# A change to a kernel

A Trainium2 kernel in raw Bass. Each change is traced through the code before it is run; then its result is given, and at the end why.

## The inputs

From the reference program:

~~~python
D_MODEL = 1024
BATCH = 1
SEQ = 1024
DEPTH = 1
DEC_BATCH = 8
DEC_SEQ = 1
PAST_LEN = 256
PAGE_SIZE = 128
HEAD_DIM = 64
DIL_PAIRS = ((128, 1), (512, 4), (2048, 16))
N_DIL = 3
H_G = D_MODEL // 256
N_A_HEADS = N_DIL * H_G
H_B = D_MODEL // 128
A_W = N_A_HEADS * HEAD_DIM
B_W = H_B * HEAD_DIM
N_IN = 3 * A_W + 3 * B_W + 2 * D_MODEL
BLK = 128
Q_BLK = 128
ALIBI_MAX = 8.0
SB_BIAS_INIT = -6.0
N_GROUPS = 4
E_PER = 8
N_EXPERTS = N_GROUPS * E_PER
TOP_K = 2
D_EXPERT = D_MODEL // 2
PLE_DIM = 256
EPS = 1e-6
kernel_name = 'dilated_stickbreak_hmoe_decoder_step'
_drawn_inputs = setup_inputs
def setup_inputs(seed: int = 0) -> dict:
    key = jax.random.key(seed)
    ks = iter(jax.random.split(key, 40))
    nrm = lambda shape, scale: jax.random.normal(next(ks), shape, jnp.float32) * scale
    gain = lambda shape: 1.0 + nrm(shape, 0.02)
    n_pages = PAST_LEN // PAGE_SIZE
    used = DEC_BATCH * n_pages
    n_pool = used + max(1, used // 4)
    page_table = jax.random.permutation(next(ks), n_pool)[:used].reshape(DEC_BATCH, n_pages).astype(jnp.int32)
    return {
        'x_prompt': nrm((BATCH, SEQ, D_MODEL), 1.0),
        'x_sample': nrm((DEC_BATCH, DEC_SEQ, D_MODEL), 1.0),
        'cache_win1': nrm((DEPTH, DEC_BATCH, min(DIL_PAIRS[0][0], PAST_LEN), 2, H_G, HEAD_DIM), 1.0),
        'cache_win2': nrm((DEPTH, DEC_BATCH, min(DIL_PAIRS[1][0], PAST_LEN), 2, H_G, HEAD_DIM), 1.0),
        'cache_win3': nrm((DEPTH, DEC_BATCH, min(DIL_PAIRS[2][0], PAST_LEN), 2, H_G, HEAD_DIM), 1.0),
        'cache_sb': nrm((DEPTH, n_pool, PAGE_SIZE, 2, H_B, HEAD_DIM), 1.0),
        'page_table': page_table,
        'p_prompt': nrm((DEPTH, BATCH, SEQ, PLE_DIM), 1.0),
        'p_sample': nrm((DEPTH, DEC_BATCH, DEC_SEQ, PLE_DIM), 1.0),
        'g_mix': gain((DEPTH, D_MODEL)),
        'w_in': nrm((DEPTH, D_MODEL, N_IN), D_MODEL ** -0.5),
        'w_oa': nrm((DEPTH, H_G * HEAD_DIM, D_MODEL), (H_G * HEAD_DIM) ** -0.5),
        'w_ob': nrm((DEPTH, B_W, D_MODEL), B_W ** -0.5),
        'b_sb': SB_BIAS_INIT + nrm((DEPTH, H_B), 0.5),
        'w_out': nrm((DEPTH, D_MODEL, D_MODEL), D_MODEL ** -0.5),
        'g_moe': gain((DEPTH, D_MODEL)),
        'w_rg': nrm((DEPTH, D_MODEL, N_GROUPS), D_MODEL ** -0.5),
        'b_rg': nrm((DEPTH, N_GROUPS), 0.01),
        'w_re': nrm((DEPTH, D_MODEL, N_GROUPS * E_PER), D_MODEL ** -0.5),
        'b_re': nrm((DEPTH, N_GROUPS * E_PER), 0.01),
        'w_up': nrm((DEPTH, N_EXPERTS, D_MODEL, D_EXPERT), D_MODEL ** -0.5),
        'w_gate': nrm((DEPTH, N_EXPERTS, D_MODEL, D_EXPERT), D_MODEL ** -0.5),
        'w_down': nrm((DEPTH, N_EXPERTS, D_EXPERT, D_MODEL), D_EXPERT ** -0.5),
        'g_ple': gain((DEPTH, D_MODEL)),
        'w_pg': nrm((DEPTH, D_MODEL, D_MODEL), D_MODEL ** -0.5),
        'w_pp': nrm((DEPTH, PLE_DIM, D_MODEL), PLE_DIM ** -0.5),
        'g_final': gain((D_MODEL,)),
    }
def setup_inputs(seed=0):
    import zlib
    import numpy as np
    out = dict(_drawn_inputs(seed))
    spreads = {}
    factors = {'g_mix': 2.838,
     'b_sb': 2.972,
     'b_rg': 24.183,
     'b_re': 13.815,
     'g_ple': 59.159,
     'g_final': 7.838,
     'cache_sb': 8.0,
     'g_moe': 3.97}
    for name, (base, spread) in spreads.items():
        noise = np.random.default_rng([zlib.crc32(name.encode()), seed]).standard_normal(out[name].shape)
        drawn = base * np.exp(spread * noise) if base else spread * noise
        out[name] = __import__('jax').numpy.asarray(drawn.astype(out[name].dtype))
    for name, factor in factors.items():
        out[name] = (out[name] * factor).astype(out[name].dtype)
    return out
~~~

## The kernel

This version passes the check below. Parts that the changes do not touch are left out, as marked.

~~~python
from contextlib import ExitStack
import concourse.bass as bass
from concourse import mybir
F32 = mybir.dt.float32
F32R = mybir.dt.float32r
I32 = mybir.dt.int32
ALU = mybir.AluOpType
ACT = mybir.ActivationFunctionType
AX = mybir.AxisListType.X
P = 128
D = 1024
KD = D // P
SEQ = 1024
DEC = 8
NT = SEQ + DEC
QT = SEQ // P
TT = QT + 1
# ... lines 18 to 26 left out
NSPLIT = 3
# ... lines 28 to 30 left out
NG, EPG = 4, 8
NE = NG * EPG
NR = NG + NE
# ... lines 34 to 56 left out
def clear(pool, ids):
    low = ids[0]
    for a, b in zip(ids, ids[1:] + [None]):
        if b != a + 1:
            pool.sem_clear(range(low, a + 1))
            low = b
def rows(t):
    return P if t < QT else DEC
def products(pe, out, w_high, w_low, m_high, m_low, first, last):
    pe.matmul(out, w_low, m_high, start=first, stop=False)
    pe.matmul(out, w_high, m_low, start=False, stop=False)
    return pe.matmul(out, w_high, m_high, start=False, stop=last)
class Ahead:
    def __init__(self, g, hold, sem):
        flat2 = g["u2"][:, :, :].rearrange("p t d -> p (t d)")
        u = g["u"][:, :, :].rearrange("p k n -> p (k n)")
        GW = H_G * HD
# ... lines 74 to 95 left out
    def own_row(self, eng, dst, own_at, x, done_sem):
        at = self.N1 + self.N2 + x
# ... lines 98 to 109 left out
def norm_and_project(nc, g, x_of):
    ctx = ExitStack()
    with ctx:
        sb = lambda n, s, d=F32: ctx.enter_context(nc.sbuf_tensor(n, s, d))
        sem = lambda n: ctx.enter_context(nc.semaphore(n))
# ... lines 115 to 122 left out
        wide = [ctx.enter_context(nc.psum_tensor(f"p_acc{j}", [P, 512], F32)) for j in range(4)]
        last_slice = [turn_ps[1][:, 4 * b:4 * b + 4, :].rearrange("p k n -> p (k n)") for b in range(2)]
        acc = [wide[0], wide[1], last_slice[0], wide[2], wide[3], last_slice[1]]
# ... lines 126 to 130 left out
        acc_full, zc_full, tail_full, tail_read, tp_full, zk_full, wh_full, wl_full, uh_full, ul_full = map(sem, (
# ... lines 132 to 134 left out
        R = 4
        flat_u = g["u"][:, :, :].rearrange("p k n -> p (k n)")
        xt = [flat_u[:, n * D:(n + 1) * D] for n in range(R)]
# ... lines 138 to 140 left out
        x_in = [sem(f"n_x_in{j}") for j in range(R)]
# ... lines 142 to 152 left out
        GROUPS = [(0, 4), (4, 4)]
# ... lines 154 to 328 left out
        def _(dve):
# ... lines 330 to 348 left out
            def low(t):
                r, at = rows(t), slice(t * P, t * P + rows(t))
                dve.wait_ge(uh_full, t + 1)
                dve.tensor_tensor(ul[:, :, at], turn_ps[t % 2][:, :, 0:r], uh[:, :, at], ALU.subtract).then_inc(ul_full, 1)
# ... lines 353 to 385 left out
        def _(pool):
# ... lines 387 to 392 left out
            def step(it, shift, kept):
                for b in range(2):
                    at = bass.ds((it * 2 + (b + shift)) * P, P)
# ... lines 396 to 418 left out
def window_rows(g):
    ztok = g["ztok"]
    GW = H_G * HD
# ... lines 422 to 430 left out
def stick_and_gates(nc, g, c0):
    ctx = ExitStack()
    with ctx:
        sb = lambda n, s, d=F32: ctx.enter_context(nc.sbuf_tensor(n, s, d))
        sem = lambda n: ctx.enter_context(nc.semaphore(n))
        ps = lambda n, s: ctx.enter_context(nc.psum_tensor(n, s, F32))
        ORDER = (7, 0, 6, 1, 5, 2, 4, 3)
        PAIRS = H_B // 2
# ... lines 439 to 459 left out
        S = ps("s_S", [P, 2, HALF])
        tp = [ps(f"s_tp{j}", [P, 512]) for j in range(2)]
        O = [ps(f"s_O{j}", [P, 512]) for j in range(2)]
        acc = [ps(f"s_g_acc{j}", [P, 512]) for j in range(2)]
# ... lines 464 to 471 left out
        gwh_full, gwl_full, acc_full, gate_full = map(sem, ("s_wh_full", "s_wl_full", "s_acc_full", "s_gate_full"))
# ... lines 473 to 536 left out
        def _(pe):
# ... lines 538 to 566 left out
            def gates(m0, m1):
                for m in range(m0, m1):
# ... lines 569 to 574 left out
                    kk, part = divmod(x, 3)
# ... lines 576 to 691 left out
def dilated(nc, g):
    ctx = ExitStack()
    with ctx:
        sb = lambda n, s, d=F32: ctx.enter_context(nc.sbuf_tensor("d_" + n, s, d))
        sem = lambda n: ctx.enter_context(nc.semaphore("d_" + n))
        ps = lambda n, s: ctx.enter_context(nc.psum_tensor("d_" + n, s, F32))
        PAIRS = H_G // 2
        STRIDE = DIL[1][1]
        UNITS = 2 * QT
        TOTAL = PAIRS * UNITS
# ... lines 702 to 728 left out
        at = lambda lag: {score_step(a) + lag: a for a in range(TOTAL)}
# ... lines 730 to 762 left out
        acc = sb("acc", [P, PAIRS, SEQ])
# ... lines 764 to 775 left out
        S = [[ps(f"S{n}{b}", [P, 512]) for b in range(2)] for n in range(2)]
# ... lines 777 to 994 left out
        def _(act):
# ... lines 996 to 1026 left out
            for s in range(LAST):
                if s in evict_at:
                    keep(evict_at[s])
                if s in at_evict and place(at_evict[s])[1] < QT:
# ... lines 1031 to 1033 left out
                    act.activation(acc[:, p_, queries(u)], O[:, 0:P], ACT.Copy).then_inc(oa_read, 1)
                if s in at_turn:
# ... lines 1036 to 1039 left out
                    act.activation(pT[:, a % 2, 1, 0:n], tp[1][:, 0:n], ACT.Copy).then_inc(pT_full[1], 1)
# ... lines 1041 to 1051 left out
        def _(dve):
            dve.wait_ge(drawn, 1)
            for x in range(N_DIL):
                if x < 2:
                    dve.tensor_scalar(md[:, x, :], dist[:, :], -8.0 * DIL[x][1], None, ALU.mult).then_inc(bias_step, 1)
                else:
# ... lines 1058 to 1061 left out
                    dve.scalar_tensor_tensor(out=md[:, x, :], in0=dist[:, :], scalar=-8.0 * STRIDE, in1=off[:, x, :],
                                             op0=ALU.mult, op1=ALU.add).then_inc(bias_step, 1)
# ... lines 1064 to 1069 left out
            for s in range(LAST):
# ... lines 1071 to 1080 left out
                if s in at_evict and place(at_evict[s])[1] >= QT:
# ... lines 1082 to 1086 left out
                    dve.tensor_tensor(t, t, O[:, 0:P], ALU.add).then_inc(ob_read, 1)
# ... lines 1088 to 1115 left out
                if s in at_sum:
                    p_ = at_sum[s]
                    dve.wait_ge(sum_full, p_ + 1)
                    dve.tensor_tensor(total[:, p_, :, :], den[:, p_, 0, :, :], sum_ps, ALU.add).then_inc(total_step, 1)
# ... lines 1120 to 1125 left out
                if s in at_done:
# ... lines 1127 to 1129 left out
                    dve.tensor_tensor(oaT[:, p_, 0:SEQ], acc[:, p_, :], inv[:, p_, :], ALU.mult).then_inc(fin, 1)
def decode_and_gates(nc, g, chunks):
    ctx = ExitStack()
    with ctx:
        sb = lambda n, s, d=F32: ctx.enter_context(nc.sbuf_tensor(n, s, d))
        sem = lambda n: ctx.enter_context(nc.semaphore(n))
        ps = lambda n, s: ctx.enter_context(nc.psum_tensor(n, s, F32))
        GW = H_G * HD
# ... lines 1138 to 1143 left out
        GROUPS = chunks * NSPLIT
# ... lines 1145 to 1153 left out
        BANK = 512
# ... lines 1155 to 1179 left out
        acc = [ps(f"g_acc{j}", [P, 512]) for j in range(3)]
# ... lines 1181 to 1198 left out
        gwh_full, gwl_full, acc_full, gate_full = map(sem, ("g_wh_full", "g_wl_full", "g_acc_full", "g_gate_full"))
# ... lines 1200 to 1203 left out
        def _(sp):
# ... lines 1205 to 1212 left out
            sp.wait_ge(es_full, DEC * PG)
            for b in range(2):
                sp.wait_ge(g["pool_dma"][b], ROWS_OUT)
            sp.dma_start(o["q"][:, :], g["zT"][3 * CA, :, 0:SEQ]).then_inc(o["qkv_in"][0], 16)
            sp.dma_start(o["k"][:, :], g["zT"][3 * CA + CB, :, 0:SEQ]).then_inc(o["qkv_in"][0], 16)
# ... lines 1218 to 1222 left out
        def _(pool):
# ... lines 1224 to 1253 left out
            for j in range(QUADS):
                then(pool.affine_select(out=by_head(d_mask, H_G), in_=by_head(d_mask, H_G), compare_op=ALU.not_equal, fill=1.0,
                                        base=-(QUAD + H_G) * j, pattern=[[-QUADS * H_G, DEC // QUADS], [-1, H_G], [0, HD]],
                                        channel_multiplier=1))
            d_pick_v = d_pick.rearrange("p (x j) -> p x j", j=QUADS)
            rows_of = [[-QUADS * H_G, DEC // QUADS], [-(QUAD + H_G), QUADS]]
# ... lines 1260 to 1279 left out
        def _(dve):
# ... lines 1281 to 1285 left out
            def cut(c):
                dve.wait_ge(gwh_full, c + 1)
                dve.tensor_tensor(gwl[:, c % 2, :, :], gw[c % 2], gwh[:, c % 2, :, :],
                                  ALU.subtract).then_inc(gwl_full, 1)
            def dilated_scores(x):
# ... lines 1291 to 1293 left out
                dve.tensor_reduce(s[:, x, :], K[:, x, :, :].rearrange("p b (h d) -> p (b h) d", d=HD), AX,
                                  ALU.add).then_inc(scored, 1)
# ... lines 1296 to 1299 left out
                dve.scalar_tensor_tensor(out=sv, in0=sv, scalar=SCALE,
                                         in1=bias[:, x, :].unsqueeze(1).to_broadcast([P, DEC, H_G]),
                                         op0=ALU.mult, op1=ALU.subtract).then_inc(s_full, 1)
# ... lines 1303 to 1322 left out
            def stick_scores(b):
# ... lines 1324 to 1329 left out
                for x in range(PG):
                    dve.tensor_reduce(es[:, x, b, :], PK[:, b, x, :].rearrange("p (h d) -> p h d", d=HD), AX,
                                      ALU.add).then_inc(es_full, 1)
            def stick_chain():
# ... lines 1334 to 1338 left out
                then(dve.tensor_tensor_scan(cum[:, ::-1], ew[:, ::-1], er[:, ::-1], 0.0, ALU.add, ALU.add))
                dve.tensor_tensor(z, z, cum, ALU.subtract).then_inc(al_full, 1)
            cut(0)
            for n in range(STEPS):
# ... lines 1343 to 1354 left out
                if n == D_VALUES + 2:
                    outputs(oaT[:, :, SEQ:NT], oT_ps, oT_full)
# ... lines 1357 to 1365 left out
                if n == S_VALUES + 2:
                    outputs(obT[:, :, SEQ:NT], eoT_ps, eoT_full)
        @block.scalar
        def _(act):
            def load_gate(c):
                act.dma_start(gw[c % 2], win_v[:, :, QKV + c * P:QKV + (c + 1) * P]).then_inc(gw_in[c % 2], 16)
            def cut(c):
                act.wait_ge(gw_in[c % 2], 16 * (c // 2 + 1))
                need(act, acc_full, (c - 1) * NSPLIT)
                act.activation(gwh[:, c % 2, :, :], gw[c % 2], ACT.Copy).then_inc(gwh_full, 1)
# ... lines 1376 to 1378 left out
            def evict(grp):
# ... lines 1380 to 1385 left out
                act.wait_ge(acc_full, grp + 1)
                act.activation(gate[:, c % 2, x * NS:(x + 1) * NS], acc[grp % 3][:, 0:NS], ACT.Copy).then_inc(gate_full, 1)
# ... lines 1388 to 1391 left out
            act.dma_start(Qs[:, :, :], ztok[SEQ:NT, 3 * A_W:3 * A_W + B_W].unsqueeze(0)
                          .broadcast_to([P, DEC, B_W])).then_inc(eq_in, 16)
            act.preload_act_table_set("natural_log_exp_and_others")
            for b in range(DEC):
                act.dma_start(e_bias[b * H_B:(b + 1) * H_B, :], g["b_sb"].rearrange("a (h x) -> (a h) x", x=1))\
                    .then_inc(ebias_in, 16)
            for n in range(STEPS):
# ... lines 1399 to 1404 left out
                if n == S_SCORES_T:
                    act.wait_ge(esT_full, 1)
                    act.wait_ge(ebias_in, 16 * DEC)
# ... lines 1408 to 1415 left out
                if n < GROUPS:
                    evict(n)
        @block.tensor
        def _(pe):
            def gates(grp, between):
# ... lines 1421 to 1424 left out
                for kk in range(KD):
                    last = products(pe, acc[grp % 3][:, 0:NS], gwh[:, c % 2, kk, :], gwl[:, c % 2, kk, :], uh[:, kk, t],
                                    ul[:, kk, t], kk == 0, kk == KD - 1)
                    if kk == KD - 1:
                        last.then_inc(acc_full, 1)
# ... lines 1430 to 1448 left out
            def dilated_outputs():
                pe.wait_ge(d_own_full, 1)
                for c in range(2):
                    for half in range(2):
                        at = half * GW + c * P
                        last = pe.matmul(oT_ps[:, c, :], d_own[:, at:at + P], d_pick, start=(half == 0), stop=(half == 1),
# ... lines 1455 to 1463 left out
            for n in range(STEPS):
# ... lines 1465 to 1477 left out
                if n == S_SCORES_T:
                    pe.wait_ge(es_full, DEC * PG)
# ... lines 1480 to 1487 left out
                if n == S_VALUES:
                    pe.wait_ge(aT_read, 1)
                    pe.wait_ge(ev_in, 16 * DEC * PG)
# ... lines 1491 to 1494 left out
                if n < GROUPS:
                    laid = {D_VALUES: dilated_values, S_VALUES: stick_values}
                    gates(n, laid.get(n))
def merge_and_residual(nc, g, x_of):
    ctx = ExitStack()
    with ctx:
        sb = lambda n, s, d=F32: ctx.enter_context(nc.sbuf_tensor(n, s, d))
# ... lines 1502 to 1514 stand in the diff
            inside[t] = list(range(n_groups, n_groups + len(PLACES.get(t, ()))))
            n_groups += len(inside[t])
# ... lines 1517 to 1522 stand in the diff
        raw = flat2[:, 0:RAW * D].rearrange("p (k n) -> p k n", k=RAW)
        u2 = flat2[:, 0:2 * D].rearrange("p (b n) -> p b n", b=2)
        u2T = flat2[:, 2 * D:3 * D].rearrange("p (k n) -> p k n", k=KD)
        gm = flat2[:, 3 * D:4 * D]
        OA, SPARE = CB * NT, (CB + 2) * NT
        sq = flat2[:, OA:OA + D]
        near = sb("r_near", [P, 2 * 3 * BANK + D])
        slot = [near[:, 0:3 * BANK], near[:, 3 * BANK:6 * BANK], flat2[:, SPARE:SPARE + 3 * BANK]]
        xt = [flat2[:, OA + D:OA + 2 * D], near[:, 6 * BANK:6 * BANK + D], flat2[:, SPARE + 3 * BANK:SPARE + 3 * BANK + D]]
        wo = [xt[1], xt[2]]
        wr = sb("r_wr", [P, KD, NR])
        br = sb("r_br", [P, NR])
        st = sb("r_st", [P, 3, TT])
        acc = [ps(f"r_acc{j}", [P, D]) for j in range(2)]
        tp = ps("r_tp", [P, KD // 2, P])
        lg = ps("r_lg", [P, 64])
# ... lines 1539 to 1542 left out
        x_in, h_out = ([sem(f"r_{n}{j}") for j in range(XT)] for n in ("x_in", "h_out"))
        oh_full, ol_full, woh_full, wol_full, sig_full, full, pa_full, pb_full, summed, mh_full, ml_full = map(sem, (
            "m_oh_full", "m_ol_full", "m_wh_full", "m_wl_full", "m_sig_full", "m_full", "m_pa_full", "m_pb_full", "m_summed",
            "m_mh_full", "m_ml_full"))
        wh_full, wl_full, small_in, acc_full, h_full, ssq, mean, root, inv, u2_full, tp_full, u2T_full, lg_full, lg_read, cleared = \
            map(sem, ("r_wh_full", "r_wl_full", "r_small_in", "r_acc_full", "r_h_full", "r_ssq", "r_mean", "r_root", "r_inv",
                      "r_u2_full", "r_tp_full", "r_u2T_full", "r_lg_full", "r_lg_read", "r_cleared"))
        moved = [g["pool_dma"][2], g["pool_dma"][3]]
        logit, oaT, gT, ybT, ident = g["logit"], g["oaT"], g["gT"], g["ybT"], g["ident"]
        kp = lambda t: g[t].rearrange("a (k p) n -> p (a k) n", p=P)
        desc, thr, me, zero, real, ones, tri, ident_of, column, past = (g["t_const"][n] for n in (
            "desc", "thr", "me", "zero", "real", "ones", "tri", "ident_of", "column", "past"))
        const, NTHR = g["t_const_set"], NB + 1
        block = ctx.enter_context(nc.Block())
        def part(j, x):
            _, _, q, _, n = GROUPS[j]
# ... lines 1559 to 1568 stand in the diff
                _, c, q, t0, n = GROUPS[j]
                need(sp, ml_full, j - SLOTS_ + 1)
                for x, src in enumerate((gT[c:c + q, :, t0:t0 + n], gT[KD + c:KD + c + q, :, t0:t0 + n], ybT[c:c + q, :, t0:t0 + n])):
                    sp.dma_start(split(part(j, x), j), src.rearrange("c p n -> p c n")).then_inc(g_in[j % SLOTS_], 16)
            def load_out(k):
                need(sp, wl_full, k - RAW + 1)
                sp.dma_start(raw[:, k % RAW, :], kp("w_out")[:, k, :]).then_inc(w_in[k % RAW], 16)
            def load_x(t):
# ... lines 1577 to 1583 stand in the diff
            load_out(0)
            load_out(1)
            load_gates(1)
            load_out(2)
            load_out(3)
            sp.wait_ge(ol_full, KA)
            load_x(0)
            for k in range(RAW, KD):
                load_out(k)
            load_gates(2)
            sp.dma_start(wr[:, :, 0:NG], kp("w_rg")).then_inc(small_in, 16)
            sp.dma_start(wr[:, :, NG:NR], kp("w_re")).then_inc(small_in, 16)
            sp.dma_start(br[:, 0:NG], g["b_rg"].broadcast_to([P, NG])).then_inc(small_in, 16)
            sp.dma_start(br[:, NG:NR], g["b_re"].broadcast_to([P, NE])).then_inc(small_in, 16)
            sp.wait_ge(wl_full, KD)
            sp.dma_start(gm, g["g_moe"].broadcast_to([P, D])).then_inc(small_in, 16)
            sp.wait_ge(wol_full, KA)
            for t in range(1, XT):
                load_x(t)
            for t in range(TT):
                for j in inside[t]:
                    if j + 1 < len(GROUPS):
                        load_gates(j + 1)
                if t >= 1 and t + XT - 1 < TT:
                    load_x(t + XT - 1)
            sp.wait_ge(g["kept"], 16 * len(window_rows(g)))
        @block.tensor
        def _(pe):
            def group(j):
                _, c, q, t0, n = GROUPS[j]
                need(pe, pa_full, j - 1)
                if j == 0:
                    pe.wait_ge(ol_full, KA)
                    pe.wait_ge(wol_full, KA)
                for i in range(q):
                    cols = slice((c + i) * P, (c + i + 1) * P)
                    for k in range(KA):
                        last = products(pe, bank[j % 2][:, i * n:(i + 1) * n], woh[:, k, cols], wol[:, k, cols],
# ... lines 1622 to 1628 stand in the diff
                for k in range(KD // 2):
                    at = (half * KD // 2 + k) * P
# ... lines 1631 to 1637 stand in the diff
                need(pe, lg_read, v)
                for k in range(KD):
                    last = pe.matmul(lg[0:r, 0:NR], u2T[:, k, 0:r], wr[:, k, :], start=(k == 0), stop=(k == KD - 1))
                last.then_inc(lg_full, 1)
# ... lines 1642 to 1648 stand in the diff
                    if t == 0:
# ... lines 1650 to 1656 stand in the diff
                    if k in PLACES.get(t, ()):
                        group(inside[t][PLACES[t].index(k)])
                    if k == 1 and t >= 2:
                        logits(t - 2)
                    if k == 5 and t >= 1:
                        turn(t - 1, 0)
# ... lines 1663 to 1669 left out
        def _(act):
            def opened(j):
                act.wait_ge(g_in[j % SLOTS_], 48 * (j // SLOTS_ + 1))
                _, _, q, _, n = GROUPS[j]
                two = slot[j % SLOTS_][:, 0:2 * BANK].rearrange("p (x n) -> p x n", x=2)[:, :, 0:q * n]
# ... lines 1675 to 1700 stand in the diff
                act.activation(oh[:, k, :], oaT[:, k, :], ACT.Copy).then_inc(oh_full, 1)
            opened(0)
            high_out(0)
            high_out(1)
            opened(1)
            high_out(2)
            high(0)
            high_out(3)
            high(1)
            for k in range(4, KD):
                high_out(k)
            opened(OPENING)
            for t in range(TT + 1):
                if t >= 1:
                    square(t - 1)
                for n, j in enumerate(inside.get(t, ())):
                    if j + 1 < len(GROUPS):
                        opened(j + 1)
                    high(j)
                    if n == 0 and t >= 1:
                        norm_root(t - 1)
# ... lines 1722 to 1725 left out
            for j in range(XT):
                act.wait_ge(h_out[j], 16 * len(range(j, TT, XT)))
        @block.vector
        def _(dve):
            def gated(j):
                _, _, q, _, n = GROUPS[j]
                dve.wait_ge(sig_full, j + 1)
                dve.tensor_tensor(part(j, 1), part(j, 1), part(j, 2), ALU.mult).then_inc(pb_full, 1)
                dve.wait_ge(full, j + 1)
                dve.tensor_tensor(part(j, 0), part(j, 0), bank[j % 2][:, 0:q * n], ALU.mult).then_inc(pa_full, 1)
                dve.wait_ge(pa_full, j + 1)
                dve.wait_ge(pb_full, j + 1)
# ... lines 1738 to 1758 stand in the diff
                if t == 0:
                    dve.wait_ge(small_in, 16 * 5)
                need(dve, tp_full, 2 * (t - 1))
                need(dve, moved[t % 2], 16 * (t // 2))
# ... lines 1763 to 1777 stand in the diff
                dve.wait_ge(oh_full, k + 1)
                dve.tensor_tensor(ol[:, k, :], oaT[:, k, :], oh[:, k, :], ALU.subtract).then_inc(ol_full, 1)
            low_out(0)
            low_out(1)
            gated(0)
            low_out(2)
            low(0)
            gated(1)
            low_out(3)
            low(1)
            for k in range(4, KD):
                low_out(k)
            dve.wait_ge(cleared, 1)
            for t in range(TT + 2):
                if 1 <= t <= TT:
                    added(t - 1)
                for n, j in enumerate(inside.get(t, ())):
                    gated(j)
                    if n == 0 and t >= 1:
                        norm_mean(t - 1)
                    low(j)
                    if n == 0 and t >= 1:
# ... lines 1800 to 1808 left out
        def _(pool):
            clear(pool, g["past_sems"])
            pool.memset(logit[:, QT, :], 0.0).then_inc(cleared, 1)
# ... lines 1812 to 1822 left out
            then(pool.affine_select(out=real[:, QT:TT], in_=real[:, QT:TT], compare_op=ALU.is_ge, fill=0.0,
                                    base=DEC - 1, pattern=[[0, 1]], channel_multiplier=-1))
# ... lines 1825 to 1831 left out
def route(nc, g, p_all, p_last):
    ctx = ExitStack()
    with ctx:
        sb = lambda n, s, d=F32: ctx.enter_context(nc.sbuf_tensor("t_" + n, s, d))
        sem = lambda n: ctx.enter_context(nc.semaphore("t_" + n))
# ... lines 1837 to 1857 left out
        flat2 = g["u2"][:, :, :].rearrange("p t d -> p (t d)")
# ... lines 1859 to 1869 left out
        pp_out, x_in, idx, idx_full, gather_due = (g[n] for n in ("pp_out", "x_x_in", "x_idx", "x_idx_full", "x_gather_due"))
# ... lines 1871 to 1877 left out
        moved = g["pool_dma"][2:4]
        logit, wt, meta, meta_row, from_token, to_row = (g[n] for n in (
            "logit", "wt", "meta", "meta_row", "from_token", "to_row"))
        block = ctx.enter_context(nc.Block())
        @block.gpsimd
        def _(pool):
# ... lines 1884 to 1888 left out
            pool.tensor_tensor(wppl[:, :, :], wpp[:, :, :], wpph[:, :, :], ALU.subtract).then_inc(wppl_full, 1)
            for t in range(TT):
# ... lines 1891 to 1893 left out
                pool.tensor_tensor(pTl[:, t % 2, :, 0:r], pT[:, t % 2, :, 0:r], pTh[:, t % 2, :, 0:r], ALU.subtract)\
                    .then_inc(pTl_full, 1)
            for b in range(2):
                pool.wait_ge(moved[b], 16 * len(range(b, TT, 2)))
            pool.wait_ge(g["x_x_clear"], 2)
            pool.wait_ge(listed, 1)
            for b in range(2):
# ... lines 1901 to 1903 left out
                pool.indirect_dma_start(g["x_x"][:, b, :], None, g["xs"][0:NT, :],
                                        bass.IndirectOffsetOnAxis(ap=idx[:, 0, b:b + 1], axis=0), bounds_check=NT - 1, oob_is_err=False)\
                    .then_inc(x_in[b], 16)
        @block.sync
        def _(sp):
            sp.dma_start(wpp[:, :, :], g["w_pp"].rearrange("a (k p) n -> p (a k) n", p=P)).then_inc(wpp_in, 16)
            for b in range(2):
                sp.wait_ge(moved[b], 16 * len(range(b, TT, 2)))
            sp.dma_start(pt[:, 0:QT, :], p_all).then_inc(p_in, 16)
            sp.dma_start(pt[0:DEC, QT, :], p_last).then_inc(p_in, 16)
# ... lines 1914 to 1926 left out
        def _(act):
            def halves(t):
# ... lines 1929 to 1931 left out
                act.activation(pT[:, t % 2, :, 0:r], tpp[t % 2][:, :, 0:r], ACT.Copy).then_inc(pT_full, 1)
                need(act, pp_full, t - 1)
                act.wait_ge(pT_full, t + 1)
                act.activation(pTh[:, t % 2, :, 0:r], pT[:, t % 2, :, 0:r], ACT.Copy).then_inc(pTh_full, 1)
            def keep(t):
# ... lines 1937 to 1939 left out
                act.activation(pps[0:r, t % 2, :], pp[t % 2][0:r, :], ACT.Copy).then_inc(pps_full, 1)
                act.wait_ge(pps_full, t + 1)
                act.dma_start(g["pp_kept"][t * P:t * P + r, :], pps[0:r, t % 2, :]).then_inc(pp_out[t % 2], 16)
            def high(n, half):
                act.wait_ge(g[f"x_w{n}_in"][half], 16)
                act.activation(g[f"x_w{n}h"][:, HALVES[half], :], g["x_w" + n][:, HALVES[half], :], ACT.Copy)\
                    .then_inc(g[f"x_{n}h_full"], 1)
            act.wait_ge(wpp_in, 16)
            act.activation(wpph[:, :, :], wpp[:, :, :], ACT.Copy).then_inc(wpph_full, 1)
# ... lines 1949 to 1953 left out
            for t in range(TT):
# ... lines 1955 to 1960 left out
                if t in first:
                    high(*first[t])
            high("u", 1)
        @block.tensor
        def _(pe):
# ... lines 1966 to 1973 left out
            def product(t):
# ... lines 1975 to 1981 left out
                for c in range(2):
                    cols = slice(c * 512, (c + 1) * 512)
                    for k in range(KP):
                        last = products(pe, pp[t % 2][0:r, cols], pTh[:, t % 2, k, 0:r], pTl[:, t % 2, k, 0:r],
                                        wpph[:, k, cols], wppl[:, k, cols], k == 0, k == KP - 1)
# ... lines 1987 to 2008 left out
        def _(dve):
# ... lines 2010 to 2016 left out
            g4, e32 = logit[:, :, 0:NG], logit[:, :, NG:NR]
# ... lines 2018 to 2025 left out
            dve.tensor_tensor(a4[:, :, :], g4, wide(gmax[:, :], NG), ALU.subtract).then_inc(gexp_in, 1)
# ... lines 2027 to 2030 left out
            then(dve.tensor_scalar(a32[:, :, :], a32[:, :, :], -NEG, NEG, ALU.mult, ALU.add))
            then(dve.tensor_tensor(el[:, :, :], el[:, :, :], a32[:, :, :], ALU.add))
            first_max(el[:, :, :], NE, m1, a32[:, :, :], oh1[:, :, :])
            then(dve.scalar_tensor_tensor(out=el[:, :, :], in0=oh1[:, :, :], scalar=3 * NEG, in1=el[:, :, :],
                                          op0=ALU.mult, op1=ALU.add))
            first_max(el[:, :, :], NE, m2, a32[:, :, :], oh2[:, :, :])
            dve.tensor_tensor(e2[:, :], m2[:, :], m1[:, :], ALU.subtract).then_inc(eexp_in, 1)
            then(dve.tensor_tensor(both[:, :, :], oh1[:, :, :], oh2[:, :, :], ALU.add))
# ... lines 2039 to 2093 left out
def experts(nc, g):
    ctx = ExitStack()
    with ctx:
        sb = lambda n, s, d=F32: ctx.enter_context(nc.sbuf_tensor("x_" + n, s, d))
        sem = lambda n: ctx.enter_context(nc.semaphore("x_" + n))
        ps = lambda n, s: ctx.enter_context(nc.psum_tensor("x_" + n, s, F32))
# ... lines 2100 to 2111 left out
        x_in = g["x_x_in"]
# ... lines 2113 to 2121 left out
        xs, ys, meta_row, ident, from_token, to_row = (g[n] for n in ("xs", "ys", "meta_row", "ident", "from_token", "to_row"))
# ... lines 2123 to 2174 left out
        def _(pe):
            def turn(new, b, it):
                pe.wait_ge(x_in[b], it * 16 + 16)
# ... lines 2178 to 2203 left out
            def down(n, b, it):
                pe.wait_ge(hl_full, n + 1)
                need(pe, y_read, n * 2)
                for k in range(KF):
                    pe.wait_ge(dl_full, n * KF + (k + 1))
                    for c in range(2):
                        cols = slice(c * 512, (c + 1) * 512)
# ... lines 2211 to 2234 left out
        def _(act):
# ... lines 2236 to 2239 left out
            def high(n, w, wh, w_in, used, full):
                need(act, used, n)
                for half in range(2):
                    act.wait_ge(w_in[half], n * 16 + 16)
                    act.activation(wh[:, HALVES[half], :], w[:, HALVES[half], :], ACT.Copy).then_inc(full, 1)
            def high_down(n, b, it):
                act.wait_ge(d_in[b], it * 16 + 16)
                need(act, d_used, n)
                for k in range(KF):
                    act.activation(wdh[:, k, :], wd[:, b, k, :], ACT.Copy).then_inc(dh_full, 1)
            def high_hidden(n):
                act.wait_ge(tph_full, n + 1)
                act.activation(hh[:, :, :], tph[:, :, :], ACT.Copy).then_inc(hh_full, 1)
            def output(n, b, it):
                act.wait_ge(d_used, n + 1)
                need(act, y_out[b], it * 16)
                for c in range(2):
                    act.activation(y[:, b, c * 512:(c + 1) * 512], Y[c][:, :], ACT.Copy).then_inc(y_read, 1)
# ... lines 2258 to 2290 left out
        def _(dve):
# ... lines 2292 to 2294 left out
            def low(n, half, w, wh, wl, high_full, full):
                dve.wait_ge(high_full, n * 2 + (half + 1))
                s = HALVES[half]
                dve.tensor_tensor(wl[:, s, :], w[:, s, :], wh[:, s, :], ALU.subtract).then_inc(full, 1)
            def gated(n):
                dve.wait_ge(sg_full, n + 1)
                need(dve, hm_full, n)
                dve.tensor_tensor(gs[:, :], sg[:, :], G[:, :], ALU.mult).then_inc(gs_full, 1)
# ... lines 2303 to 2375 left out
def finish(nc, g, y_of):
    ctx = ExitStack()
    with ctx:
        sb = lambda n, s, d=F32: ctx.enter_context(nc.sbuf_tensor("f_" + n, s, d))
        sem = lambda n: ctx.enter_context(nc.semaphore("f_" + n))
        ps = lambda n, s: ctx.enter_context(nc.psum_tensor("f_" + n, s, F32))
        C = D // 2
# ... lines 2383 to 2438 left out
        def _(pe):
            for t in range(TT + 1):
# ... lines 2441 to 2448 left out
                if t >= 1:
                    v, r = t - 1, rows(t - 1)
                    pe.wait_ge(uTl_full, v + 1)
                    for c in range(2):
                        need(pe, sig_full, (v - 1) * 2 + c + 1)
                        cols = slice(c * C, (c + 1) * C)
# ... lines 2455 to 2499 left out
        def _(dve):
# ... lines 2501 to 2529 left out
            def gated(v):
                r = rows(v)
                dve.wait_ge(sig_full, 2 * v + 2)
                dve.wait_ge(pps_in[v % 2], 16 * (v // 2 + 1))
                need(dve, y_out[v % 2], 16 * (v // 2))
                dve.tensor_tensor(yo[0:r, v % 2, :], sig[0:r, v % 2, :], pps[0:r, v % 2, :], ALU.mult)\
                    .then_inc(h_full, 1)
                dve.wait_ge(h_full, 2 * v + 1)
                dve.tensor_tensor(h[0:r, v, :], h[0:r, v, :], yo[0:r, v % 2, :], ALU.add).then_inc(h_full, 1)
# ... lines 2539 to 2565 left out
def build(nc, g):
    ctx = ExitStack()
    with ctx:
        def dram(n, s, d=F32):
            return nc.dram_tensor(n, s, d, kind="Internal").ap()
        def sb(n, s, d=F32):
            return ctx.enter_context(nc.sbuf_tensor(n, s, d))
# ... lines 2573 to 2578 left out
        g["gT"] = nc.dram_tensor("gT", (2 * KD, P, NT), F32, kind="Internal").ap()
        g["xs"] = nc.dram_tensor("xs", (NT, D), F32, kind="Internal").ap()
        g["ys"] = nc.dram_tensor("ys", (ASG, D), F32, kind="Internal").ap()
# ... lines 2582 to 2585 left out
        g["meta"] = nc.dram_tensor("meta", (P, 4), I32, kind="Internal").ap()
        g["ident"] = sb("ident", [P, P])
        g["ident_set"] = ctx.enter_context(nc.semaphore("ident_set"))
        g["pool_dma"] = [ctx.enter_context(nc.semaphore("pool_dma_" + n)) for n in (
# ... lines 2590 to 2595 left out
        g["logit"] = sb("logit", [P, TT, NR])
# ... lines 2597 to 2600 left out
        xs = g["x_sample"].rearrange("b s d -> (b s) d")
        x_of = lambda t: xp[t, :, :] if t < QT else xs
# ... lines 2603 to 2609 left out
        with nc.sbuf_tensor("u2", [P, TT, D], F32) as u2:
# ... lines 2611 to 2616 left out
            opened = ExitStack()
            ahead_sem = lambda n: ctx.enter_context(nc.semaphore(n))
            with nc.sbuf_tensor("s_bias0", [P, 2], F32) as bias0, nc.sbuf_tensor("u", [P, KD, NT], F32) as g["u"]:
# ... lines 2620 to 2623 left out
                part = [shared[:, n * SEQ:(n + 1) * SEQ] for n in range(8)]
# ... lines 2625 to 2653 left out
            g["x_x_in"], g["pp_out"] = ([ctx.enter_context(nc.semaphore(f"{n}{b}")) for b in range(2)] for n in ("x_x_in", "pp_out"))
# ... lines 2655 to 2689 left out
~~~

## The check

Each version is built for the chip and then run in the instruction-level simulator with its race detector on. The run must end, and the outputs must be finite and agree with the reference within bounds. A version can fail by a data race, a semaphore race, a deadlock, NaN or inf, wrong values, a read of memory that it has not written, or a refusal by the build. The simulator fills memory that was never written with NaN and refuses most reads of bytes that still belong to an earlier tile. The race detector takes semaphore waits and drains, with what follows from them, as order. Queue order serves between TensorE's matmuls and transposes, except in the row-tile case below; on another engine it does not order a compute instruction's write after an earlier compute instruction's read, whatever the distance. It also counts as data races, when nothing orders them, two engines on one PSUM bank and 32-partition quadrant, reads included; two matmuls from different row tiles of one tiling mode into one bank and quadrant; and two Pool instructions in which different Q7 cores both read or both write the same 16 partitions, the cores being counted from each operand's start partition. A wait on an engine's compute instruction covers its earlier compute instructions. Most reads of SBUF or PSUM bytes last written under another tensor's name are refused, padding included.

## Change 1, to the kernel above

~~~diff
--- before.py
+++ after.py
@@ -1502,13 +1502,14 @@
         sem = lambda n: ctx.enter_context(nc.semaphore(n))
         ps = lambda n, s: ctx.enter_context(nc.psum_tensor(n, s, F32))
         KA, RAW, SLOTS_, XT, BANK, RING = 2, 4, 3, 3, 512, 6
-        SLICES = [(0, 1), (1, 3), (3, 6), (6, TT)]
-        GROUPS = []
+        tile = lambda n: QT if n == 0 else n - 1
+        SLICES = [(QT, TT), (0, 1), (1, 3), (3, 6), (6, QT)]
+        GROUPS, first_at = [], lambda a: 0 if a == QT else a + 1
         for a, b in SLICES:
             t0, n = a * P, min(b * P, NT) - a * P
             q = min(KD, BANK // n)
-            GROUPS += [(a, c, q, t0, n) for c in range(0, KD, q)]
-        PLACES = {0: (0, 1, 2, 3), 1: (0, 2, 4, 6), 2: (0, 1, 3, 5), 3: (0, 2, 4), 4: (0, 2, 4), 5: (0, 2)}
+            GROUPS += [(first_at(a), c, q, t0, n) for c in range(0, KD, q)]
+        PLACES = {0: (1, 4), 1: (0, 2, 4, 6), 2: (0, 2, 4, 6), 3: (0, 2, 4, 6), 4: (1, 4), 5: (1, 4)}
         OPENING = sum(a == 0 for a, *_ in GROUPS)
         inside, n_groups = {}, OPENING
         for t in range(TT):
@@ -1517,6 +1518,7 @@
         ready = [sum(a <= t for a, *_ in GROUPS) for t in range(TT)]
         wh, wl = (sb(n, [P, KD, D], F32R) for n in ("r_wh", "r_wl"))
         mTh, mTl = (sb(n, [P, KD, RING * P], F32R) for n in ("r_mTh", "r_mTl"))
+        mdh, mdl = (sb(n, [P, KD, DEC], F32R) for n in ("r_mdh", "r_mdl"))
         oh, ol = (sb(n, [P, KA, NT], F32R) for n in ("m_oh", "m_ol"))
         woh, wol = (sb(n, [P, KA, D], F32R) for n in ("m_wh", "m_wl"))
         flat2 = g["u2"][:, :, :].rearrange("p t d -> p (t d)")
@@ -1559,10 +1561,10 @@
             return slot[j % SLOTS_][:, x * BANK:x * BANK + q * n]
         def split(t, j):
             return t.rearrange("p (c n) -> p c n", c=GROUPS[j][2])
-        def merged(t, j):
+        def merged(t, of_decode, j):
             _, c, q, t0, n = GROUPS[j]
             at = t0 % (RING * P)
-            return t[:, c:c + q, at:at + n]
+            return of_decode[:, c:c + q, :] if t0 == SEQ else t[:, c:c + q, at:at + n]
         @block.sync
         def _(sp):
             def load_gates(j):
@@ -1577,7 +1579,7 @@
                 if t >= XT:
                     sp.wait_ge(u2_full, t - XT + 1)
                     sp.wait_ge(h_out[t % XT], 16 * (t // XT))
-                sp.dma_start(xt[t % XT][0:rows(t), :], x_of(t)).then_inc(x_in[t % XT], 16)
+                sp.dma_start(xt[t % XT][0:rows(tile(t)), :], x_of(tile(t))).then_inc(x_in[t % XT], 16)
             for k in range(KA):
                 sp.dma_start(wo[k], kp("w_oa")[:, k, :]).then_inc(wo_in[k], 16)
             load_gates(0)
@@ -1622,7 +1624,7 @@
                                         oh[:, k, t0:t0 + n], ol[:, k, t0:t0 + n], k == 0, k == KA - 1)
                 last.then_inc(full, 1)
             def turn(v, half):
-                r = rows(v)
+                r = rows(tile(v))
                 if half == 0:
                     pe.wait_ge(u2_full, v + 1)
                 need(pe, u2T_full, 2 * v + half)
@@ -1631,7 +1633,7 @@
                     last = pe.transpose(tp[:, k, 0:r], u2[0:r, v % 2, at:at + P], ident[0:r, 0:r])
                 last.then_inc(tp_full, 1)
             def logits(v):
-                r = rows(v)
+                r = rows(tile(v))
                 if v == 0:
                     pe.wait_ge(small_in, 16 * 5)
                 pe.wait_ge(u2T_full, 2 * v + 2)
@@ -1642,7 +1644,8 @@
             for j in range(OPENING):
                 group(j)
             for t in range(TT):
-                r, at = rows(t), t % RING * P
+                r, at = rows(tile(t)), tile(t) % RING * P
+                high, low = (mdh, mdl) if tile(t) == QT else (mTh[:, :, at:at + P], mTl[:, :, at:at + P])
                 need(pe, h_full, t - 1)
                 pe.wait_ge(ml_full, ready[t])
                 for k in range(KD):
@@ -1650,7 +1653,7 @@
                         pe.wait_ge(wl_full, k + 1)
                     for c in range(2):
                         cols = slice(c * 512, (c + 1) * 512)
-                        last = products(pe, acc[t % 2][0:r, cols], mTh[:, k, at:at + r], mTl[:, k, at:at + r],
+                        last = products(pe, acc[t % 2][0:r, cols], high[:, k, 0:r], low[:, k, 0:r],
                                         wh[:, k, cols], wl[:, k, cols], k == 0, k == KD - 1)
                     if k == KD - 1:
                         last.then_inc(acc_full, 1)
@@ -1675,26 +1678,25 @@
                 act.activation(two, two, ACT.Sigmoid).then_inc(sig_full, 1)
             def high(j):
                 act.wait_ge(summed, j + 1)
-                first_tile = GROUPS[j][0]
-                if first_tile >= RING:
-                    act.wait_ge(acc_full, SLICES[-1][1] - RING)
-                act.activation(merged(mTh, j), split(part(j, 2), j), ACT.Copy).then_inc(mh_full, 1)
+                if GROUPS[j][3] == RING * P:
+                    act.wait_ge(acc_full, first_at(QT - RING))
+                act.activation(merged(mTh, mdh, j), split(part(j, 2), j), ACT.Copy).then_inc(mh_full, 1)
             def high_out(k):
                 act.wait_ge(w_in[k % RAW], 16 * (k // RAW + 1))
                 act.activation(wh[:, k, :], raw[:, k % RAW, :], ACT.Copy).then_inc(wh_full, 1)
             def square(t):
-                r = rows(t)
+                r = rows(tile(t))
                 act.wait_ge(h_full, t + 1)
                 act.activation(sq[0:r, :], xt[t % XT][0:r, :], ACT.Square, accum_out=st[0:r, 0, t:t + 1]).then_inc(ssq, 1)
-                act.dma_start(g["h_kept"][t * P:t * P + r, :], xt[t % XT][0:r, :]).then_inc(h_out[t % XT], 16)
+                act.dma_start(g["h_kept"][tile(t) * P:tile(t) * P + r, :], xt[t % XT][0:r, :]).then_inc(h_out[t % XT], 16)
             def norm_root(t):
-                r = rows(t)
+                r = rows(tile(t))
                 act.wait_ge(mean, t + 1)
                 act.activation(st[0:r, 1, t:t + 1], st[0:r, 1, t:t + 1], ACT.Sqrt).then_inc(root, 1)
             def row_out(t):
-                r = rows(t)
+                r = rows(tile(t))
                 act.wait_ge(u2_full, t + 1)
-                act.dma_start(g["xs"][t * P:t * P + r, :], u2[0:r, t % 2, :]).then_inc(moved[t % 2], 16)
+                act.dma_start(g["xs"][tile(t) * P:tile(t) * P + r, :], u2[0:r, t % 2, :]).then_inc(moved[t % 2], 16)
             for k in range(KA):
                 act.wait_ge(wo_in[k], 16)
                 act.activation(woh[:, k, :], wo[k], ACT.Copy).then_inc(woh_full, 1)
@@ -1738,21 +1740,21 @@
                 dve.tensor_tensor(part(j, 2), part(j, 0), part(j, 1), ALU.add).then_inc(summed, 1)
             def low(j):
                 dve.wait_ge(mh_full, j + 1)
-                dve.tensor_tensor(merged(mTl, j), split(part(j, 2), j), merged(mTh, j), ALU.subtract).then_inc(ml_full, 1)
+                dve.tensor_tensor(merged(mTl, mdl, j), split(part(j, 2), j), merged(mTh, mdh, j), ALU.subtract).then_inc(ml_full, 1)
             def low_out(k):
                 dve.wait_ge(wh_full, k + 1)
                 dve.tensor_tensor(wl[:, k, :], raw[:, k % RAW, :], wh[:, k, :], ALU.subtract).then_inc(wl_full, 1)
             def added(t):
-                r = rows(t)
+                r = rows(tile(t))
                 dve.wait_ge(x_in[t % XT], 16 * (t // XT + 1))
                 dve.wait_ge(acc_full, t + 1)
                 dve.tensor_tensor(xt[t % XT][0:r, :], xt[t % XT][0:r, :], acc[t % 2][0:r, :], ALU.add).then_inc(h_full, 1)
             def norm_mean(t):
-                r = rows(t)
+                r = rows(tile(t))
                 dve.wait_ge(ssq, t + 1)
                 dve.tensor_scalar(st[0:r, 1, t:t + 1], st[0:r, 0, t:t + 1], 1.0 / D, EPS, ALU.mult, ALU.add).then_inc(mean, 1)
             def normed(t):
-                r = rows(t)
+                r = rows(tile(t))
                 dve.wait_ge(root, t + 1)
                 dve.reciprocal(st[0:r, 2, t:t + 1], st[0:r, 1, t:t + 1]).then_inc(inv, 1)
                 dve.wait_ge(inv, t + 1)
@@ -1763,15 +1765,15 @@
                 dve.scalar_tensor_tensor(out=u2[0:r, t % 2, :], in0=xt[t % XT][0:r, :], scalar=st[0:r, 2, t:t + 1],
                                          in1=gm[0:r, :], op0=ALU.mult, op1=ALU.mult).then_inc(u2_full, 1)
             def turned(v):
-                r = rows(v)
+                r = rows(tile(v))
                 need(dve, lg_full, v)
                 for half in range(2):
                     dve.wait_ge(tp_full, 2 * v + half + 1)
                     dve.tensor_copy(u2T[:, half * KD // 2:(half + 1) * KD // 2, 0:r], tp[:, :, 0:r]).then_inc(u2T_full, 1)
             def biased(v):
-                r = rows(v)
+                r = rows(tile(v))
                 dve.wait_ge(lg_full, v + 1)
-                dve.tensor_tensor(logit[0:r, v, :], lg[0:r, 0:NR], br[0:r, :], ALU.add).then_inc(lg_read, 1)
+                dve.tensor_tensor(logit[0:r, tile(v), :], lg[0:r, 0:NR], br[0:r, :], ALU.add).then_inc(lg_read, 1)
             for k in range(KA):
                 dve.wait_ge(woh_full, k + 1)
                 dve.tensor_tensor(wol[:, k, :], wo[k], woh[:, k, :], ALU.subtract).then_inc(wol_full, 1)
~~~

### Trace

1. Hunks in order.
 - Hunk 1: new `tile`, `first_at`, `SLICES`, `GROUPS`, `PLACES`; `OPENING`, `inside` and `ready` follow from them.
 - Hunk 2: new SBUF tensors `mdh`, `mdl` [128, 8, 8] F32R.
 - Hunk 3: `merged` takes a decode tensor when `t0 == SEQ`.
 - Hunk 4: `load_x` indexes rows and source by `tile(t)`.
 - Hunks 5 and 6: row counts in `turn` and `logits`.
 - Hunk 7: PE main loop picks `high, low` from `mdh, mdl` or the ring.
 - Hunk 8: `products` operands.
 - Hunk 9: `high` ring guard; `square`, `norm_root`, `row_out` use `tile(t)`.
 - Hunks 10 and 11: DVE `low`, `added`, `norm_mean`, `normed`, `turned`, `biased`.
 - The prologues of SP, ACT and DVE are not in the diff.

2. Group table. With QT = 8, TT = 9, NT = 1032:
 - a = 8: t0 = 1024, n = 8, q = 8, one group (0), first use 0.
 - a = 0: n = 128, q = 4, groups 1 and 2, first use 1.
 - a = 1: n = 256, q = 2, groups 3 to 6, first use 2.
 - a = 3: n = 384, q = 1, groups 7 to 14, first use 4.
 - a = 6: n = 256, q = 2, groups 15 to 18, first use 7.

 That is 19 groups. `OPENING` counts first use 0, so it drops from 2 to 1. The `PLACES` entries number 2+4+4+4+2+2 = 18, and 1 + 18 = 19 closes the count. `inside` is {0: [1, 2], 1: [3..6], 2: [7..10], 3: [11..14], 4: [15, 16], 5: [17, 18]}.

3. `ready` is [1, 3, 7, 7, 15, 15, 15, 19, 19]. PE at step 1 waits `ml_full` 3, and groups 1 and 2 were issued in step 0. Step 4 needs 15, and groups up to 14 come in steps 1 to 3. Step 7 needs 19, and group 18 comes in step 5. The PE schedule is consistent.

4. Ring guard. Tiles 6 and 7 fall on ring columns 0 and 1, held by tiles 0 and 1, which are steps 1 and 2. `GROUPS[j][3] == 768` waits `acc_full` at `first_at(2)` = 3, meaning steps 0 to 2 are done. This closes. Tile 8 no longer touches the ring, since `mdh` and `mdl` hold it.

5. Decode operands. `merged(mTh, mdh, 0)` is [128, 8, 8] and `split(part(0, 2), 0)` is 64 elements as [128, 8, 8]. The matmul reads `high[:, k, 0:8]`, written by `high(0)` and `low(0)` under those names before `ml_full` 1. The growth is 512 bytes a partition, so a space sum is skipped.

6. Is `OPENING` = 1 in step with the unchanged prologues? ACT runs `opened(0)`, `high_out(0)`, `high_out(1)`, `opened(1)`, `high_out(2)`, `high(0)`, `high_out(3)`, `high(1)`, `high_out(4..7)`, then `opened(OPENING)`, which is now `opened(1)` again. Before, it was `opened(2)`. DVE runs `gated(0)`, `low(0)`, `gated(1)`, `low(1)` in its prologue, and its loop at t = 0 walks `inside[0]` = [1, 2], so `gated(1)` and `low(1)` come again. ACT's loop at t = 0 also issues `high(1)` a second time. Groups 0 and 1 are treated as opening work by two engines, while PE opens only group 0.

7. Does the prologue hang before the repeats? DVE `gated(1)` waits `full` 2. PE runs `group(0)`, then step 0 with `ml_full` 1. That comes from `low(0)`, which precedes `gated(1)`. At k = 0 and k = 1 PE needs `wl_full` 1 and 2, given by `low_out(0)` and `low_out(1)`, both earlier on DVE. After k = 1 it runs `group(1)`; `need(pe, pa_full, 0)` asks nothing. So `full` reaches 2, `gated(1)` goes on, `summed` reaches 2, and ACT `high(1)` and DVE `low(1)` pass. No hang here; both engines reach their repeats.

8. The repeated `opened(1)` on ACT. Its wait is `g_in[1]` at 48, long met. Then `act.activation(two, two, ACT.Sigmoid)` reads and writes slot 1, parts 0 and 1, q*n = 512 columns each, and brings `sig_full` from 2 to 3. ACT has seen `summed` 2 by then, so the first `gated(1)` is finished and this write is ordered after it.

9. Is it ordered with the second `gated(1)` on DVE? DVE's last wait on ACT is `wh_full` 8 in `low_out(7)`, which covers `high_out(7)` and not the activation after it. `cleared` comes from Pool. The second `gated(1)` then does `dve.wait_ge(sig_full, 2)`, met since the first `opened(1)`. It runs `tensor_tensor(part(1, 1), part(1, 1), part(1, 2), MULT)`. Nothing waits for `sig_full` 3 before this read and write of `part(1, 1)`. ACT in turn waits for nothing of the second `gated(1)` before its activation. Both touch the same bytes of `slot[1]` unordered, with a write on each side. That is a data race on any schedule.

10. The same call has a second fault. Its waits `pa_full` 2 and `pb_full` 2 were met by the first call, so the final ADD reads parts 0 and 1 without a wait on the multiplies just issued. The Trainium skill (VectorE page) says the drain between Vector instructions does not make a same-engine read after write safe.

11. SP side. The prologue issues `load_gates(0)`, `load_gates(1)`, `load_gates(2)`. The loop at t = 0 takes j = 1 and issues `load_gates(2)` again. `need(sp, ml_full, 0)` asks nothing. Three more DMAs write slot 2 with no wait on the first three, and `g_in[2]` climbs to 96 while `opened(2)` waits for 48. That is a DMA write race and also an ambiguous semaphore wait. It comes after SP's `wl_full` 8 wait, the `gm` load and two `load_x` calls, so later than the ACT and DVE pair, which meets just after `low_out(7)`.

12. Values would be wrong as well, since group 1 would be squashed by a sigmoid twice and multiplied by its own sum, but that shows only at the end. The remaining hunks (rows, `x_of`, `h_kept`, `xs`, `logit` by `tile(t)`) agree with each other; `moved` and `h_out` counts still depend on the step index alone.

13. Weighing. The certain and earliest fault is the unordered access to `slot[1]` between ACT's repeated sigmoid and DVE's repeated `gated(1)`. Next comes the missing wait inside that same call, then the doubled load of slot 2 with its doubled `g_in[2]` increments. No hang precedes them. The forecast is a report of a data race, with a semaphore race on `g_in[2]` as the lesser alternative.

Verdict before the run: it fails with a data race (chance of passing: 2 in 100).

### Result

The version failed with a data race.

~~~text
RaceCondition: Single-core race (core 0)
READ(r_near) without proper synchronization with prior op WRITE(r_near) which is Activation instruction #804, but this READ is only synchronized with Activation instructions through #803.
Prior Instruction I-10857 : ACT Activation wait:S[m_g_in1]>=48 out=[dt.float32@r_near_set+1536:[[4096, 128], [1, 1024]]] in=[dt.float32@r_near_set+1536:[[4096, 128], [1, 1024]], 0, 1, 0] func=ActivationFunctionType.Sigmoid  update:S[m_sig_full]++1
Current Instruction I-11044 : DVE TensorTensor wait:S[m_sig_full]>=2 out=[dt.float32@r_near_set+2048:[[4096, 128], [1, 512]]] in=[dt.float32@r_near_set+2048:[[4096, 128], [1, 512]], dt.float32@r_near_set+2560:[[4096, 128], [1, 512]]] op=AluOpType.mult  update:S[m_pb_full]++1
~~~

## Trying a fix

Steps 6, 8 and 9 found it. Instruction I-10857 is the repeated `opened(1)`; I-11044, waiting only `m_sig_full` >= 2, is the repeated `gated(1)` on slot 1 of `r_near`. `OPENING` must match the two-group prologues, which also removes step 11's second `load_gates(2)`.

~~~diff
--- before.py
+++ after.py
@@ -1510,6 +1510,6 @@
             q = min(KD, BANK // n)
             GROUPS += [(first_at(a), c, q, t0, n) for c in range(0, KD, q)]
-        PLACES = {0: (1, 4), 1: (0, 2, 4, 6), 2: (0, 2, 4, 6), 3: (0, 2, 4, 6), 4: (1, 4), 5: (1, 4)}
-        OPENING = sum(a == 0 for a, *_ in GROUPS)
+        PLACES = {0: (4,), 1: (0, 2, 4, 6), 2: (0, 2, 4, 6), 3: (0, 2, 4, 6), 4: (1, 4), 5: (1, 4)}
+        OPENING = 2
         inside, n_groups = {}, OPENING
         for t in range(TT):
~~~

Groups 0 and 1 now open on every engine, and 2 + 1 + 4 + 4 + 4 + 2 + 2 = 19 places every group once. `inside[0]` becomes [2]; later entries keep their groups, so `ready` still holds. `group(2)` at k = 4 needs only `pa_full` 1, and `load_gates(3)` needs `ml_full` 1, both from the prologue. The remaining risk is an order in left-out lines that the first race hid; a pass is likely. Chance of passing: 86 in 100.

The patched version passed the check.

The run confirms that matching `OPENING` to the prologues cures the fault and leaves none that the check reports; the patched version was not run on a chip. No wait was added. It gives up a part of the change: PE again runs `group(1)` before step 0, where the change opened the decode group alone. Another place, not tried, was the prologues: cutting `opened(1)` and `high(1)` from that of ACT, with `opened(OPENING)` kept, `gated(1)` and `low(1)` from that of DVE, and `load_gates(2)` from that of SP.

## Why change 1 failed

The rule, from the message and the check, is that a wait met by an earlier increment does not order a later one. Before the change each group was handled once, so each count stood for one activation. A chip would be harmed: the Trainium skill's architecture page calls unsynced concurrent access a real hazard, and by the code the doubled work is wrong even in order.

The trace in hindsight. The forecast was right: steps 6 and 9 decided the case, and their counts hold. The result settles that no hang or refusal comes first. The unguarded ADD of step 10, the doubled `load_gates(2)` of step 11 and the wrong values of step 12 were not reported by the failing run. The patched version has none of them, since group 1 is gated once and group 2 loaded once.

To carry over. When a reordered work list changes how many items count as opening work, compare that count with every hand-written prologue on every engine. An item handled twice meets waits that its first handling has already satisfied.
